# A change to a kernel

A Trainium2 kernel in raw Bass. Each change is traced through the code before it is run; then its result is given, and at the end why.

## The inputs

From the reference program:

~~~python
D_MODEL = 1024
BATCH = 1
SEQ = 512
DEPTH = 2
DEC_BATCH = 8
DEC_SEQ = 1
PAST_LEN = 1024
PAGE_SIZE = 128
N_A_LAYERS = DEPTH // 2
N_B_LAYERS = DEPTH - N_A_LAYERS
RET_HEADS = 4
RET_DK = D_MODEL // RET_HEADS
RET_DV = 2 * RET_DK
RET_CHUNK = 128
ROPE_BASE = 10000.0
DIFF_HEADS = 8
DIFF_DH = D_MODEL // (2 * DIFF_HEADS)
DIFF_W = DIFF_HEADS * 2 * DIFF_DH
Q_BLOCK = 128
REL_BUCKETS = 32
REL_MAX_DIST = 128
FFN_DIM = 2816
LN_EPS = 1e-5
DEEPNORM_ALPHA = (2.0 * DEPTH) ** 0.25
DEEPNORM_BETA = (8.0 * DEPTH) ** -0.25
kernel_name = "yoco_retention_diffattn_decoder_step"
_drawn_inputs = setup_inputs
def setup_inputs(seed: int = 0) -> dict:
    key = jax.random.key(seed)
    ks = jax.random.split(key, 20)
    f32 = jnp.float32
    n_pages = PAST_LEN // PAGE_SIZE
    n_used = DEC_BATCH * n_pages
    n_pool = n_used + n_used // 4
    def nrm(k, shape, scale):
        return jax.random.normal(k, shape, f32) * scale
    perm = jax.random.permutation(ks[5], n_pool)[:n_used]
    return {
        "x_prompt": nrm(ks[0], (BATCH, SEQ, D_MODEL), 1.0),
        "x_sample": nrm(ks[1], (DEC_BATCH, DEC_SEQ, D_MODEL), 1.0),
        "state_ret": nrm(ks[2], (N_A_LAYERS, DEC_BATCH, RET_HEADS, RET_DK, RET_DV), 0.5),
        "cache_k": nrm(ks[3], (n_pool, PAGE_SIZE, DIFF_HEADS, 2 * DIFF_DH), 1.0),
        "cache_v": nrm(ks[4], (n_pool, PAGE_SIZE, DIFF_HEADS, 2 * DIFF_DH), 1.0),
        "page_table": perm.reshape(DEC_BATCH, n_pages).astype(jnp.int32),
        "ln_g": 1.0 + nrm(ks[6], (DEPTH, 3, D_MODEL), 0.02),
        "ln_b": nrm(ks[7], (DEPTH, 3, D_MODEL), 0.02),
        "ffn_w_in": nrm(ks[8], (DEPTH, 2, D_MODEL, 2 * FFN_DIM), D_MODEL ** -0.5),
        "ffn_w_out": nrm(ks[9], (DEPTH, 2, FFN_DIM, D_MODEL), DEEPNORM_BETA * FFN_DIM ** -0.5),
        "ret_w_in": nrm(ks[10], (N_A_LAYERS, D_MODEL, 2 * RET_HEADS * RET_DK + 2 * RET_HEADS * RET_DV), D_MODEL ** -0.5),
        "ret_w_out": nrm(ks[11], (N_A_LAYERS, RET_HEADS * RET_DV, D_MODEL), DEEPNORM_BETA * (RET_HEADS * RET_DV) ** -0.5),
        "w_kv": nrm(ks[12], (D_MODEL, 2 * DIFF_W), D_MODEL ** -0.5),
        "diff_w_q": nrm(ks[13], (N_B_LAYERS, D_MODEL, DIFF_W), D_MODEL ** -0.5),
        "diff_w_o": nrm(ks[14], (N_B_LAYERS, DIFF_W, D_MODEL), DEEPNORM_BETA * DIFF_W ** -0.5),
        "diff_lambda": nrm(ks[15], (N_B_LAYERS, 4, DIFF_DH), 0.1),
        "diff_subln_g": 1.0 + nrm(ks[16], (N_B_LAYERS, 2 * DIFF_DH), 0.02),
        "rel_bias": nrm(ks[17], (REL_BUCKETS, DIFF_HEADS), 0.5),
    }
def setup_inputs(seed=0):
    import zlib
    import numpy as np
    out = dict(_drawn_inputs(seed))
    spreads = {}
    factors = {'diff_subln_g': 65.531}
    for name, (base, spread) in spreads.items():
        noise = np.random.default_rng([zlib.crc32(name.encode()), seed]).standard_normal(out[name].shape)
        drawn = base * np.exp(spread * noise) if base else spread * noise
        out[name] = __import__('jax').numpy.asarray(drawn.astype(out[name].dtype))
    for name, factor in factors.items():
        out[name] = (out[name] * factor).astype(out[name].dtype)
    return out
~~~

## The kernel

This version passes the check below. Parts that the changes do not touch are left out, as marked.

~~~python
import math
from contextlib import ExitStack
import numpy as np
import concourse.bass as bass
from concourse import mybir
F32 = mybir.dt.float32
F32R = mybir.dt.float32r
I32 = mybir.dt.int32
ACT = mybir.ActivationFunctionType
ALU = mybir.AluOpType
AX = mybir.AxisListType
P = 128
D = 1024
SEQ = 512
DEC = 8
T = SEQ + DEC
HALF = T // 2
KT = D // P
FFN = 2816
FT = FFN // P
DEPTH = 2
PAST = 1024
PAGE = 128
NPG = PAST // PAGE
RH = 4
DK = D // RH
DV = 2 * DK
DH = 64
NH = 8
TB = SEQ // P
# ... lines 31 to 35 left out
UC = 256
UK = 8
# ... lines 38 to 41 left out
UB, UNITS = {}, 0
for _name, _nu in STAGES:
    UB[_name] = UNITS
    UNITS += _nu
def trunk_kernel(nc, x_t, w_in, w_out, w_ret_in, w_ret_out, w_q, w_kv, w_o, ln_g, ln_b, state,
# ... lines 47 to 50 left out
    with ctx:
        base = [(nc.sbuf_base + 31) // 32 * 32]
        def at(name, shape, dt, off):
            return nc.alloc_sbuf_tensor_at(name, shape, dt, offset=off)
# ... lines 55 to 60 left out
        def sem(name):
            return ctx.enter_context(nc.semaphore(name))
        WR = new("WR", [P, 2, UK, UC])
        WH = new("WH", [P, 2, UK, UC], F32R)
        WL = new("WL", [P, 2, UK, UC], F32R)
        XH = new("XH", [P, KT, T], F32R)
        XL = new("XL", [P, KT, T], F32R)
        off_hh = base[0]
        HH = new("HH", [P, FT, T], F32R)
        off_hl = base[0]
        HL = new("HL", [P, FT, T], F32R)
        off_x = base[0]
        X = new("X", [P, KT, T])
        off_ft = base[0]
        SG = new("SG", [P, 2, T])
        HF = new("HF", [P, 2, T])
        IDN = new("IDN", [P, P])
        ONES = new("ONES", [P, P])
        LNG = new("LNG", [P, 6, KT])
        LNB = new("LNB", [P, 6, KT])
        COL = new("COL", [P, 16])
        BD = new("BD", [P, NPG, NH, 2])
        BN = new("BN", [P, NH, 2])
        PTAB = new("PTAB", [1, DEC * NPG], I32)
        off_sp = base[0]
        EPS_LN, EPS_1, SUBG, NLAM, LAMW = (COL[:, i:i + 1] for i in range(5))
# ... lines 87 to 106 left out
        RQ = at("RQ", [P, 2, T], F32, off_x)
        RK = at("RK", [P, 2, T], F32, off_x + 4160)
        RT = at("RT", [P, T], F32, off_x + 8320)
        PT = at("PT", [P, 1280], F32, off_x + 10400)
        COS = at("COS", [P, T], F32, off_sp)
        SIN = at("SIN", [P, T], F32, off_sp + 2080)
        SPR = at("SPR", [P, 2, DV], F32, off_sp + 4160)
        V8 = at("V8", [DEC, DV], F32, off_sp + 8256)
        RX = at("RX", [P, 2, T], F32, off_ft)
# ... lines 116 to 131 stand in the diff
        VN = at("VN", [P, NH, DEC], F32, off_sp + 4608)
        ST = at("ST", [P, 16], F32, off_sp + 4864)
        V8D = at("V8D", [DEC, D], F32, off_sp + 4928)
        VS = at("VS", [P, 2, T], F32, off_ft)
        small = [at(f"DS{i}", [P, P], F32, off_ft + 512 * i) for i in range(8)]
        M1, DG, PRD, SN, MB, SUMS, RC, WN = small
        WD = at("WD", [P, DEC, NPG, NH], F32, off_ft + 4160)
        end = max(off_sp + 8256 + DV * 4, off_sp + 4928 + D * 4)
        assert end <= nc.sbuf_usable_end, end - nc.sbuf_usable_end
        PS = ctx.enter_context(nc.psum_tensor("PS", [P, 8, 512], F32))
# ... lines 142 to 144 left out
        half_done = sem("half_done")
        gate_ready = [sem("gate_ready0"), sem("gate_ready1")]
        h_ready = [sem("h_ready0"), sem("h_ready1")]
        hh_ready = sem("hh_ready")
        hl_ready = sem("hl_ready")
# ... lines 150 to 160 left out
        xl_ready = sem("xl_ready")
# ... lines 162 to 174 left out
        g_ready = [sem("g_ready0"), sem("g_ready1")]
# ... lines 176 to 207 left out
        og_lo = sem("og_lo")
# ... lines 209 to 219 left out
        v_out = sem("v_out")
        head_copied = sem("head_copied")
        strip_loaded = [sem("strip_loaded0"), sem("strip_loaded1")]
        sc_done = sem("sc_done")
        ss_ready = sem("ss_ready")
        mx_ready = sem("mx_ready")
        ex_ready = sem("ex_ready")
        rc_ready = sem("rc_ready")
        s0n_ready = sem("s0n_ready")
        ww_ready = sem("ww_ready")
        wtr_done = sem("wtr_done")
        wt_ready = sem("wt_ready")
        pv_done = sem("pv_done")
        of_ready = sem("of_ready")
        pt_loaded = sem("pt_loaded")
        page_loaded = [sem(f"page_loaded{i}") for i in range(4)]
        page_used = [sem(f"page_used{i}") for i in range(4)]
        sca_ready = sem("sca_ready")
# ... lines 238 to 248 left out
        soft_step = sem("soft_step")
        res_done = [sem("res_done0"), sem("res_done1")]
        acc_zero = sem("acc_zero")
        dof_ready = sem("dof_ready")
# ... lines 253 to 259 stand in the diff
        on_lo = sem("on_lo")
        y_out = sem("y_out")
        block = ctx.enter_context(nc.Block())
        def halves(ap):
            return ap.rearrange("p (h c) -> p h c", h=2)
        def tile_ps(c):
# ... lines 266 to 271 stand in the diff
            def load(src, u, r, nk):
                sp.wait_ge(lo_ready, u * 2 + r)
                sp.dma_start(WR[:, r, 0:nk, :], src).then_inc(raw_loaded[r], 16)
            def ffn_loads(n):
                u_in, u_out = UB[f"in{n}"] // 2, UB[f"out{n}"] // 2
                with sp.Fori(0, 11) as i:
                    for r in range(2):
                        load(w_in[bass.ds(i * 2 + (22 * n + r), 1)].rearrange("a p k c -> (a p) k c"),
                             i + u_in, r, UK)
                with sp.Fori(0, 2) as i:
                    for j in range(6):
                        k0 = UK * (j % 3)
                        nk = min(UK, FT - k0)
# ... lines 285 to 326 left out
        def _(pool):
# ... lines 328 to 339 left out
            def strip(h):
                return (bias_rep[bass.ds(h, 1), P - 1:P - 1 + P * (LINE - 1)]
                        .rearrange("a (p c) -> (a p) c", p=P)[:, 0:SEQ])
# ... lines 343 to 376 left out
            pool.wait_ge(half_done, 2 * UB["q"])
            pool.memset(QB[:, :, :, :], 0.0).then_inc(qb_zero, 1)
            for i in range(4):
                pool.wait_ge(k_ready[0], i + 1)
                pool.wait_ge(k_ready[1], i + 1)
                pool.dma_start(k_t[:, bass.ds(i * 2, 2), :], KTT[:, bass.ds(i * 2, 2), :]).then_inc(k_out, 16)
            pool.wait_ge(dvt_ready, 8 * TB // 2)
            for j in range(TB):
                pool.dma_start(v_p[j], VTOK[:, j, :]).then_inc(v_out, 16)
            pool.wait_ge(v8d_ready, 8)
# ... lines 387 to 405 stand in the diff
                pool.wait_ge(strip_loaded[r], 16 * (NH // 2))
                pool.wait_ge(s_out[r], 16 * RH * 4)
            pool.wait_ge(spr_out, 16 * RH)
            pool.wait_ge(k_out, 16 * 4)
            pool.wait_ge(v_out, 16 * (TB + 1))
            pool.wait_ge(v8_out, 16 * RH)
# ... lines 412 to 419 stand in the diff
                    for k in range(nk):
                        for w, a, n in ((WH, xh, 0), (WH, xl, 1), (WL, xh, 2)):
                            for h in range(2):
                                mm = pe.matmul(PS[:, 2 * c + h, 0:HALF], w[:, r, k, c * P:c * P + P],
                                               a[:, k0 + k, h * HALF:(h + 1) * HALF],
                                               start=(first and k == 0 and n == 0),
                                               stop=(last and k == nk - 1 and n == 2))
                    mm.then_inc(half_done, 1)
            def plain(stage, n, ready, base):
                with pe.Fori(0, n // 2) as i:
# ... lines 430 to 445 stand in the diff
                    mm = pe.matmul(PS[:, 4 + h, 0:HALF], ONES[:, :], ACC[:, h * HALF:(h + 1) * HALF],
                                   start=True, stop=True)
                mm.then_inc(mean_ready, 1)
                for d in range(KT):
                    pe.wait_ge(sq_ready, KT * n + d + 1)
                    for h in range(2):
                        mm = pe.matmul(PS[:, 6 + h, 0:HALF], ONES[:, :], SQ[:, d % 2, h * HALF:(h + 1) * HALF],
                                       start=(d == 0), stop=(d == KT - 1))
# ... lines 454 to 465 left out
            pe.wait_ge(xl_ready, KT * 2)
            with pe.Fori(0, RH) as h:
                for j in range(6):
                    free = ((g_ready, 0), (rope_in, 1), (rope_in, 2), (v_ready, 1), (v_ready, 2), (g_ready, 1))[j]
# ... lines 470 to 518 left out
                for g in range(2):
                    mm = pe.matmul(PS[:, 4 + g, 0:HALF], ONES[:, :], RA[:, 1, g * HALF:(g + 1) * HALF],
# ... lines 521 to 523 left out
                pe.wait_ge(ro_ready, h * 4 + 4)
                for e in range(4):
                    pe.wait_ge(rn_sq, h * 4 + e + 1)
                    for g in range(2):
# ... lines 528 to 537 stand in the diff
            ffn(2, 3)
            layer_norm(3)
            pe.wait_ge(xl_ready, KT * 5)
            plain("q", 4, q_ready, 0)
# ... lines 542 to 546 left out
            with pe.Fori(0, 2) as i:
                for r in range(2):
                    unit(i * 2 + (UB["kv"] + 4 + r), r, UK, 0, XH, XL, True, True, (vs_ready, i * 2 + r))
                    for c in range(2):
                        pe.wait_ge(vs_ready[c], i * 2 + (r + 1))
                        pe.wait_ge(dvt_ready, i * 8 + 4 * r + 2 * c)
                        for jb in range(TB):
                            mm = pe.transpose(PS[:, 4 + jb // 2, (jb % 2) * P:(jb % 2 + 1) * P],
                                              VS[:, c, jb * P:(jb + 1) * P], IDN[:, :])
                            if jb % 2:
                                mm.then_inc(dvt_done, 1)
                        pe.wait_ge(v8d_ready, i * 4 + 2 * r + c)
# ... lines 559 to 634 stand in the diff
        @block.scalar
        def _(act):
            def ahead(half_u, r, first=False):
                act.wait_ge(raw_loaded[r], half_u * 16 + 16)
                if not first:
                    act.wait_ge(half_done, half_u * 4 + (2 * r - 2))
                act.activation(WH[:, r, :, :], WR[:, r, :, :], ACT.Copy).then_inc(hi_ready, 1)
            def ffn(n):
                u0 = UB[f"in{n}"] // 2
                with act.Fori(0, 11) as i:
                    for c in range(2):
                        act.wait_ge(half_done, i * 4 + (4 * u0 + c + 1))
                        act.wait_ge(h_ready[c], i + 11 * n)
                        act.activation(halves(SG[:, c, :]), tile_ps(c), ACT.Silu).then_inc(gate_ready[c], 1)
                    ahead(i + (u0 + 1), 0)
                    for c in range(2):
                        act.wait_ge(h_ready[c], i + (11 * n + 1))
                        act.activation(HH[:, bass.ds(i * 2 + c, 1), :].rearrange("p a c -> p (a c)"),
                                       HF[:, c, :], ACT.Copy).then_inc(hh_ready, 1)
# ... lines 654 to 689 left out
            with act.Fori(0, RH) as h:
                for j in range(6):
                    for c in range(2):
                        act.wait_ge(half_done, h * 12 + (4 * ub + 2 * j + c + 1))
                        if j < 2:
                            act.wait_ge(rope_step, h * 12 + 6 * j)
                            act.wait_ge(rn_sqm, h * 4)
                            a = act.activation(halves(RX[:, c, :]), tile_ps(c), ACT.Copy,
                                               scale=1.0 if j == 0 else DK ** -0.5)
# ... lines 699 to 729 left out
                for b in range(DEC):
                    for t in range(2):
                        act.wait_ge(sn_ready, h * 16 + max(0, 2 * b + t - 1))
                        act.activation(TMP[:, t, :], VBC[:, b, :], ACT.Copy,
                                       scale=RK[:, t, SEQ + b:SEQ + b + 1]).then_inc(kv_ready, 1)
# ... lines 735 to 761 left out
            with act.Fori(0, 2) as i:
                for r in range(2):
                    for c in range(2):
                        act.wait_ge(half_done, i * 4 + (4 * uq + 2 * r + c + 1))
# ... lines 766 to 769 left out
            with act.Fori(0, 2) as i:
                for r in range(2):
                    for c in range(2):
                        act.wait_ge(half_done, i * 4 + (4 * uk + 2 * r + c + 1))
# ... lines 774 to 777 left out
            with act.Fori(0, 2) as i:
                for r in range(2):
                    for c in range(2):
                        act.wait_ge(half_done, i * 4 + (4 * uk + 8 + 2 * r + c + 1))
                        kept = i * 4 if r == 0 else i * 4 + (c + 1)
                        act.wait_ge(v8d_done, kept)
                        act.wait_ge(vn_ready, kept)
# ... lines 785 to 826 stand in the diff
                    ahead(i + (u0 + 1), r)
            layer_norm(4)
            ffn(3)
            layer_norm(5)
        @block.vector
        def _(dve):
# ... lines 833 to 837 left out
            def residual(d, pair, c, half, ln, scale, parts=False):
                x = X[:, bass.ds(d, 1), :].rearrange("p a (h c) -> p (a h) c", h=2)
                xf = X[:, bass.ds(d, 1), :].rearrange("p a c -> p (a c)")
                dve.wait_ge(half_done, half)
                if not parts:
                    dve.scalar_tensor_tensor(x, tile_ps(c), scale, x, ALU.mult, ALU.add).then_inc(res_done[c], 1)
                    dve.wait_ge(res_done[c], pair + (4 * ln + 1))
                else:
                    hi = XH[:, bass.ds(d, 1), :].bitcast(F32).rearrange("p a (h c) -> p (a h) c", h=2)
                    lo = XL[:, bass.ds(d, 1), :].bitcast(F32).rearrange("p a c -> p (a c)")
                    dve.scalar_tensor_tensor(x, tile_ps(c), scale, hi, ALU.mult, ALU.add).then_inc(res_done[c], 1)
                    dve.wait_ge(res_done[c], pair + (4 * ln + 1))
                    dve.tensor_tensor(xf, xf, lo, ALU.add).then_inc(y_ready, 1)
                    dve.wait_ge(y_ready, d + (KT * (ln // 4) + 1))
                dve.wait_ge(acc_ready, d + KT * ln)
                dve.tensor_tensor(ACC[:, :], ACC[:, :], xf, ALU.add).then_inc(acc_ready, 1)
            def clear_acc(ln):
                dve.memset(ACC[:, :], 0.0).then_inc(acc_zero, 1)
                dve.wait_ge(acc_zero, ln + 1)
# ... lines 857 to 872 left out
            def ffn(n):
# ... lines 874 to 888 left out
                ln = (0, 2, 3, 5)[n]
# ... lines 890 to 995 left out
            dve.wait_ge(spr_out, 16 * RH)
# ... lines 997 to 1007 left out
            for m in range(2):
                dve.tensor_copy(QB[m * DH:(m + 1) * DH, :, :, m],
                                QT[m * DH:(m + 1) * DH, :, SEQ:T].rearrange("p h b -> p b h")).then_inc(qb_ready, 1)
# ... lines 1011 to 1013 left out
            with dve.Fori(0, 2) as i:
                for r in range(2):
                    for c in range(2):
                        n = 2 * r + c
                        dve.wait_ge(vs_ready[c], i * 2 + (r + 1))
                        dve.tensor_copy(VN[:, bass.ds(i * 4 + n, 1), :].rearrange("p a c -> p (a c)"),
                                        VS[:, c, SEQ:T]).then_inc(vn_ready, 1)
                        for g in range(2):
                            dve.wait_ge(dvt_done, i * 8 + (2 * n + g + 1))
                            dve.tensor_copy(VTOK[:, 2 * g:2 * g + 2, bass.ds(i * 512 + n * P, P)],
                                            PS[:, 4 + g, 0:2 * P].rearrange("p (j e) -> p j e", j=2)
                                            ).then_inc(dvt_ready, 1)
# ... lines 1026 to 1061 stand in the diff
            dve.wait_ge(sca_ready, DEC)
            dve.tensor_reduce(M1[:, :].rearrange("p (b m) -> p b m", b=DEC), SCA[:, :, :, :].rearrange("p b g m -> p b m g"),
                              AX.X, ALU.max).then_inc(pagemax_ready, 1)
            dve.tensor_tensor(PRD[:, 0:DEC * NH].rearrange("p (b h) -> p b h", b=DEC),
                              QT[:, :, SEQ:T].rearrange("p h b -> p b h"), KTT[:, :, SEQ:T].rearrange("p h b -> p b h"),
                              ALU.mult).then_inc(newprod_ready, 1)
            dve.wait_ge(pagemax_turned, 1)
            dve.tensor_reduce(MC, PS[:, 4, 0:P], AX.X, ALU.max).then_inc(soft_step, 1)
            step(1)
            dve.tensor_scalar(DG[:, :], IDN[:, :], MC, None, ALU.mult).then_inc(maxdiag_ready, 1)
            dve.wait_ge(newscore_done, 1)
            sn = SN[:, :].rearrange("p (b h m) -> p b h m", b=DEC, m=2)
            for m in range(2):
                dve.scalar_tensor_tensor(sn[:, :, :, m], PS[:, (6, 2)[m], 0:DEC * NH].rearrange("p (b h) -> p b h", b=DEC),
                                         DH ** -0.5, BN[:, :, m].unsqueeze(1).to_broadcast([P, DEC, NH]),
                                         ALU.mult, ALU.add).then_inc(soft_step, 1)
# ... lines 1078 to 1083 left out
            dve.tensor_tensor(SCA[:, :, :, :], SCA[:, :, :, :], over_pages(MB), ALU.subtract).then_inc(shifted, 1)
            dve.tensor_tensor(SN[:, :], SN[:, :], MB[:, :], ALU.subtract).then_inc(shifted, 1)
            dve.wait_ge(dec_exp, 2)
            dve.tensor_reduce(SUMS[:, :].rearrange("p (b m) -> p b m", b=DEC),
                              SCA[:, :, :, :].rearrange("p b g m -> p b m g"), AX.X, ALU.add).then_inc(pagesum_ready, 1)
            dve.wait_ge(sum_spread, 1)
            dve.tensor_tensor(RC[:, :], PS[:, 7, 0:P], SN[:, :], ALU.add).then_inc(soft_step, 1)
            step(5)
            dve.reciprocal(RC[:, :], RC[:, :]).then_inc(soft_step, 1)
            step(6)
            rc1 = RC[:, :].rearrange("p (x m) -> p x m", m=2)[:, :, 1]
            dve.tensor_scalar(rc1, rc1, NLAM, None, ALU.mult).then_inc(soft_step, 1)
            step(7)
            dve.tensor_tensor(SCA[:, :, :, :], SCA[:, :, :, :], over_pages(RC), ALU.mult).then_inc(soft_step, 1)
            dve.tensor_tensor(SN[:, :], SN[:, :], RC[:, :], ALU.mult).then_inc(soft_step, 1)
            step(9)
            sca = SCA[:, :, :, :].rearrange("p b g (h m) -> p (b g h) m", m=2)
            dve.tensor_tensor(WD[:, :, :, :].rearrange("p b g h -> p (b g h)"), sca[:, :, 0], sca[:, :, 1], ALU.add
# ... lines 1102 to 1112 stand in the diff
                              ).then_inc(new_step, 1)
# ... lines 1114 to 1126 stand in the diff
                for r in range(2):
                    for c in range(2):
                        residual(i * 4 + (2 * r + c), i * 2 + r, c, i * 4 + (4 * u0 + 2 * r + c + 1), 4,
                                 1.0 / ALPHA, True)
# ... lines 1131 to 1163 left out
def kernel(x_prompt, x_sample, state_ret, cache_k, cache_v, page_table, ln_g, ln_b, ffn_w_in, ffn_w_out,
# ... lines 1165 to 1204 left out
    outs = {"y_t": (P, KT, T), "state_p": (RH, P, 2, DV), "state_s": (DEC, RH, P, 2, DV), "k_t": (P, NH, T),
# ... lines 1206 to 1219 left out
~~~

## The check

Each version is built for the chip and then run in the instruction-level simulator with its race detector on. The run must end, and the outputs must be finite and agree with the reference within bounds. A version can fail by a data race, a semaphore race, a deadlock, NaN or inf, wrong values, a read of memory that it has not written, or a refusal by the build. The simulator fills memory that was never written with NaN and refuses most reads of bytes that still belong to an earlier tile. The race detector takes semaphore waits and drains, with what follows from them, as order. Queue order serves between TensorE's matmuls and transposes, except in the row-tile case below; on another engine it does not order a compute instruction's write after an earlier compute instruction's read, whatever the distance. It also counts as data races, when nothing orders them, two engines on one PSUM bank and 32-partition quadrant, reads included; two matmuls from different row tiles of one tiling mode into one bank and quadrant; and two Pool instructions in which different Q7 cores both read or both write the same 16 partitions, the cores being counted from each operand's start partition. A wait on an engine's compute instruction covers its earlier compute instructions. Most reads of SBUF or PSUM bytes last written under another tensor's name are refused, padding included.

## Change 1, to the kernel above

~~~diff
--- before.py
+++ after.py
@@ -116,16 +116,16 @@
         RA = at("RA", [P, 2, T], F32, off_ft + 4160)
         QT = at("QT", [P, NH, T], F32, off_hh)
         KTT = at("KTT", [P, NH, T], F32, off_hh + 16640)
-        WT = at("WT", [P, TB, SEQ], F32, off_hh + 33280)
+        WT = at("WT", [P, 1280], F32, off_hh + 33280)
         STRIP = at("STRIP", [P, 2, SEQ], F32, off_hh + 41472)
         OF = at("OF", [P, NH, T], F32, off_hl)
         o = off_hl + 16640
         VTOK = at("VTOK", [P, TB, D], F32, o)
-        SS = at("SS", [P, 2, SEQ], F32, o + 16384)
-        WW = at("WW", [P, SEQ], F32, o + 20480)
-        QHD = at("QHD", [P, SEQ], F32, o + 22528)
-        KHD = at("KHD", [P, SEQ], F32, o + 24576)
-        VHD = at("VHD", [P, TB, P], F32, o + 26624)
+        SS = [at("SS0", [P, 2, SEQ], F32, o + 16384), at("SS1", [P, 2, SEQ], F32, off_sp + 4928)]
+        QHD = [at("QHD0", [P, SEQ], F32, o + 22528), at("QHD1", [P, SEQ], F32, off_ft + 6208)]
+        KHD = [at("KHD0", [P, SEQ], F32, o + 20480), at("KHD1", [P, SEQ], F32, off_hh + 38400)]
+        VHD = [at("VHD0", [P, TB, P], F32, o + 26624), at("VHD1", [P, TB, P], F32, o + 24576)]
+        RSN = at("RSN", [P, NH, T], F32, off_hh + 16640)
         PG = at("PG", [P, 4, D], F32, off_x)
         SCA = at("SCA", [P, DEC, NPG, 2 * NH], F32, off_sp)
         QB = at("QB", [P, DEC, NH, 2], F32, off_sp + 4096)
@@ -253,7 +253,7 @@
         new_step = sem("new_step")
         on_sq = sem("on_sq")
         on_mm = sem("on_mm")
-        on_step = sem("on_step")
+        on_ln = sem("on_ln")
         on_rs = sem("on_rs")
         on_mul = sem("on_mul")
         on_hi = sem("on_hi")
@@ -266,6 +266,8 @@
             return PS[:, 2 * c:2 * c + 2, 0:HALF]
         def strip_at(jb):
             return sum(SEQ - P * j for j in range(jb))
+        def turned_at(qb):
+            return P * qb * (qb + 1) // 2
         @block.sync
         def _(sp):
             sp.dma_start(X[:, :, :], x_t).then_inc(x_loaded, 16)
@@ -387,19 +389,16 @@
             pool.dma_start(v_s, V8D[:, :]).then_inc(v_out, 16)
             for r in range(2):
                 pool.dma_start(STRIP[:, r, :], strip(r)).then_inc(strip_loaded[r], 16)
-            def head_pair(i, more):
-                for r in range(2):
-                    pool.wait_ge(pv_done, i * 2 + r)
-                    for dst, src in ((QHD[:, :], QT[:, bass.ds(i * 2 + r, 1), 0:SEQ]),
-                                     (KHD[:, :], KTT[:, bass.ds(i * 2 + r, 1), 0:SEQ])):
-                        pool.tensor_copy(dst, src.rearrange("p a c -> p (a c)")).then_inc(head_copied, 1)
-                    pool.tensor_copy(VHD[:, :, :], VTOK[:, :, bass.ds(i * (2 * P) + r * P, P)]
-                                     ).then_inc(head_copied, 1)
-                    if more:
-                        pool.wait_ge(ss_ready, i * 16 + 8 * (r + 1))
-                        pool.dma_start(STRIP[:, r, :], strip(i * 2 + (r + 2))).then_inc(strip_loaded[r], 16)
-            for i in range(NH // 2):
-                head_pair(i, i < NH // 2 - 1)
+            for h in range(NH):
+                r = h % 2
+                if h >= 2:
+                    pool.wait_ge(pv_done, h - 1)
+                pool.tensor_copy(QHD[r][:, :], QT[:, h, 0:SEQ]).then_inc(head_copied, 1)
+                pool.tensor_copy(KHD[r][:, :], KTT[:, h, 0:SEQ]).then_inc(head_copied, 1)
+                pool.tensor_copy(VHD[r][:, :, :], VTOK[:, :, h * P:(h + 1) * P]).then_inc(head_copied, 1)
+                if 1 <= h < NH - 1:
+                    pool.wait_ge(ss_ready, 8 * h)
+                    pool.dma_start(STRIP[:, 1 - r, :], strip(h + 1)).then_inc(strip_loaded[1 - r], 16)
             pool.wait_ge(x_ready, 6 * KT)
             pool.dma_start(y_t, X[:, :, :]).then_inc(y_out, 16)
             for r in range(2):
@@ -412,8 +411,24 @@
             pool.wait_ge(y_out, 16)
         @block.tensor
         def _(pe):
-            def unit(u, r, nk, k0, xh, xl, first, last, free):
+            def unit(u, r, nk, k0, xh, xl, first, last, free, fresh=None):
                 pe.wait_ge(lo_ready, u + 2)
+                if fresh:
+                    for c in range(2):
+                        if first and free:
+                            pe.wait_ge(free[0][c], free[1])
+                    for k in range(nk):
+                        pe.wait_ge(fresh[0], fresh[1] + k + 1)
+                        for c in range(2):
+                            for w, a, n in ((WH, xh, 0), (WH, xl, 1), (WL, xh, 2)):
+                                for h in range(2):
+                                    mm = pe.matmul(PS[:, 2 * c + h, 0:HALF], w[:, r, k, c * P:c * P + P],
+                                                   a[:, k0 + k, h * HALF:(h + 1) * HALF],
+                                                   start=(first and k == 0 and n == 0),
+                                                   stop=(last and k == nk - 1 and n == 2))
+                            if k == nk - 1:
+                                mm.then_inc(half_done, 1)
+                    return
                 for c in range(2):
                     if first and free:
                         pe.wait_ge(free[0][c], free[1])
@@ -430,16 +445,21 @@
                     for r in range(2):
                         unit(i * 2 + (UB[stage] + r), r, UK, 0, XH, XL, True, True, (ready, i * 2 + (base + r)))
             def ffn(n, ln):
-                pe.wait_ge(xl_ready, KT * (ln + 1))
-                with pe.Fori(0, 11) as i:
-                    unit(i * 2 + UB[f"in{n}"], 0, UK, 0, XH, XL, True, True, (h_ready, i + 11 * n))
+                def pair(i, fresh):
+                    unit(i * 2 + UB[f"in{n}"], 0, UK, 0, XH, XL, True, True,
+                         (h_ready, i + 11 * n) if n or not fresh else None, fresh)
                     unit(i * 2 + (UB[f"in{n}"] + 1), 1, UK, 0, XH, XL, True, True, (gate_ready, i + (11 * n + 1)))
-                pe.wait_ge(hl_ready, FT * (n + 1))
-                with pe.Fori(0, 2) as i:
+                pair(0, (xl_ready, KT * ln))
+                with pe.Fori(1, 11) as i:
+                    pair(i, None)
+                def outs(i, fresh):
                     for j in range(6):
                         k0 = UK * (j % 3)
-                        unit(i * 6 + (UB[f"out{n}"] + j), j % 2, min(UK, FT - k0), k0, HH, HL,
-                             j % 3 == 0, j % 3 == 2, (res_done, i * 2 + (4 * ln + j // 3)))
+                        unit(i * 6 + (UB[f"out{n}"] + j), j % 2, min(UK, FT - k0), k0, HH, HL, j % 3 == 0,
+                             j % 3 == 2, (res_done, i * 2 + (4 * ln + j // 3)) if ln or not fresh else None,
+                             (hl_ready, FT * n + k0) if fresh and j < 3 else None)
+                outs(0, True)
+                outs(1, False)
             def layer_norm(n):
                 pe.wait_ge(acc_ready, KT * (n + 1))
                 for h in range(2):
@@ -528,10 +548,10 @@
                         mm = pe.matmul(PS[:, 6 + g, 0:HALF], ONES[:, :], RX[:, e % 2, g * HALF:(g + 1) * HALF],
                                        start=(e == 0), stop=(e == 3))
                     mm.then_inc(rn_sqm, 1)
-            pe.wait_ge(og_lo, 4 * RH)
-            with pe.Fori(0, 4) as i:
+            for i in range(4):
                 for r in range(2):
-                    unit(i * 2 + (UB["ret_out"] + r), r, UK, UK * r, HH, HL, r == 0, r == 1, (res_done, i + 4))
+                    unit(i * 2 + (UB["ret_out"] + r), r, UK, UK * r, HH, HL, r == 0, r == 1, (res_done, i + 4),
+                         (og_lo, UK * r) if i == 0 else None)
             layer_norm(1)
             ffn(1, 2)
             layer_norm(2)
@@ -559,76 +579,91 @@
                         pe.transpose(PS[0:DEC, 6, 0:P], VS[:, c, SEQ:T], IDN[:, :]).then_inc(v8d_done, 1)
             pe.wait_ge(qb_ready, 2)
             pe.wait_ge(v8d_ready, 8)
-            with pe.Fori(0, NH // 2) as i:
-                for r in range(2):
-                    pe.wait_ge(head_copied, i * 6 + 3 * r + 3)
-                    for qb in range(TB):
-                        n = qb + 4 * r
-                        kw = (qb + 1) * P
-                        pe.wait_ge(ss_ready, i * 16 + 2 * n)
-                        for m in range(2):
-                            mm = pe.matmul(PS[:, 4 + m, 0:kw], QHD[m * DH:(m + 1) * DH, qb * P:(qb + 1) * P],
-                                           KHD[m * DH:(m + 1) * DH, 0:kw], start=True, stop=True)
-                        mm.then_inc(sc_done, 1)
-                        for pg in (2 * qb, 2 * qb + 1):
-                            pe.wait_ge(page_loaded[pg % 4], i * 64 + 32 * r + 16 * (pg // 4) + 16)
-                            if pg == 0:
-                                pe.wait_ge(sca_ready, i * 2 + r)
-                            for hd in range(NH):
-                                mm = pe.matmul(PS[:, 0, pg * 16 + 2 * hd:pg * 16 + 2 * hd + 2],
-                                               PG[:, pg % 4, hd * P:(hd + 1) * P],
-                                               QB[:, bass.ds(i * 2 + r, 1), hd, :].rearrange("p a m -> p (a m)"),
-                                               start=True, stop=True)
-                            mm.then_inc(page_used[pg % 4], 1)
-                        pe.wait_ge(ww_ready, i * 8 + n + 1)
-                        pe.wait_ge(wt_ready, i * 8 + n)
+            def scores(i, part, n):
+                r, qb = n // TB, n % TB
+                kw = (qb + 1) * P
+                if qb == 0:
+                    pe.wait_ge(head_copied, i * 6 + (12 * part + 3 * r + 3))
+                pe.wait_ge(ss_ready, i * 16 + (32 * part + 2 * max(n - 1, 0)))
+                for m in range(2):
+                    mm = pe.matmul(PS[:, (4, 2)[n % 2] + m, 0:kw], QHD[r][m * DH:(m + 1) * DH, qb * P:(qb + 1) * P],
+                                   KHD[r][m * DH:(m + 1) * DH, 0:kw], start=True, stop=True)
+                mm.then_inc(sc_done, 1)
+            def k_pages(i, r, a, pages):
+                for pg in pages:
+                    pe.wait_ge(page_loaded[pg % 4], i * 128 + (64 * r + 32 * a + 16 * (pg // 4) + 16))
+                    if pg == 0:
+                        pe.wait_ge(sca_ready, i * 4 + max(0, 2 * r + a - 1))
+                    for hd in range(NH):
+                        mm = pe.matmul(PS[:, a, pg * 16 + 2 * hd:pg * 16 + 2 * hd + 2],
+                                       PG[:, pg % 4, hd * P:(hd + 1) * P],
+                                       QB[:, bass.ds(i * 4 + (2 * r + a), 1), hd, :].rearrange("p a m -> p (a m)"),
+                                       start=True, stop=True)
+                    mm.then_inc(page_used[pg % 4], 1)
+            def v_pages(i, r, a, pages):
+                for pg in pages:
+                    pe.wait_ge(page_loaded[pg % 4], i * 128 + (64 * r + 32 * a + 16 * (pg // 4) + 16 + 16 * 16))
+                    if pg == 0:
+                        pe.wait_ge(dof_ready, i * 4 + max(0, 2 * r + a - 1))
+                    for hd in range(NH):
+                        mm = pe.matmul(PS[:, a, hd:hd + 1], PG[:, pg % 4, hd * P:(hd + 1) * P],
+                                       WD[:, bass.ds(i * 4 + (2 * r + a), 1), pg, hd:hd + 1].rearrange("p a m -> p (a m)"),
+                                       start=(pg == 0 and hd == 0), stop=(pg == NPG - 1),
+                                       skip_group_check=True)
+                    mm.then_inc(page_used[pg % 4], 1)
+            def heads(part, pages):
+                with pe.Fori(0, NH // 4) as i:
+                    scores(i, part, 0)
+                    for n in range(2 * TB):
+                        r, qb = n // TB, n % TB
+                        if n + 1 < 2 * TB:
+                            scores(i, part, n + 1)
+                        pages(i, r, qb // 2, range(4 * (qb % 2), 4 * (qb % 2) + 4))
+                        pe.wait_ge(ww_ready, i * 8 + (16 * part + n + 1))
+                        pe.wait_ge(wt_ready, i * 8 + (16 * part + n))
                         for kb in range(qb + 1):
-                            mm = pe.transpose(PS[:, 6, kb * P:(kb + 1) * P], WW[:, kb * P:(kb + 1) * P], IDN[:, :])
+                            mm = pe.transpose(PS[:, 6, kb * P:(kb + 1) * P], SS[n % 2][:, 0, kb * P:(kb + 1) * P],
+                                              IDN[:, :])
                         mm.then_inc(wtr_done, 1)
-                    pe.wait_ge(wt_ready, i * 8 + 4 * r + 4)
-                    pe.wait_ge(of_ready, i * 2 + r)
-                    for kb in range(TB):
-                        mm = pe.matmul(PS[:, 7, kb * P:SEQ], VHD[:, kb, :], WT[:, kb, kb * P:SEQ],
-                                       start=(kb == 0), stop=(kb == TB - 1))
-                    mm.then_inc(pv_done, 1)
+                        if qb == TB - 1:
+                            pe.wait_ge(wt_ready, i * 8 + (16 * part + n + 1))
+                            pe.wait_ge(of_ready, i * 2 + (4 * part + r))
+                            for q in range(TB):
+                                for kb in range(q + 1):
+                                    mm = pe.matmul(PS[:, 7, q * P:(q + 1) * P], VHD[r][:, kb, :],
+                                                   WT[:, turned_at(q) + kb * P:turned_at(q) + (kb + 1) * P],
+                                                   start=(kb == 0), stop=(kb == q))
+                            mm.then_inc(pv_done, 1)
+            heads(0, k_pages)
             pe.wait_ge(pagemax_ready, 1)
-            pe.wait_ge(ss_ready, 8 * NH)
+            pe.wait_ge(ss_ready, 4 * NH)
             pe.transpose(PS[:, 4, 0:P], M1[:, :], IDN[:, :]).then_inc(pagemax_turned, 1)
             pe.wait_ge(maxdiag_ready, 1)
             pe.matmul(PS[:, 5, 0:P], ONES[:, :], DG[:, :], start=True, stop=True).then_inc(max_spread, 1)
             pe.wait_ge(newprod_ready, 1)
-            pe.wait_ge(wt_ready, 4 * NH)
+            pe.wait_ge(wt_ready, 2 * NH)
             for m in range(2):
                 mm = pe.matmul(PS[:, (6, 2)[m], 0:DEC * NH], ONES[m * DH:(m + 1) * DH, :],
                                PRD[m * DH:(m + 1) * DH, 0:64], start=True, stop=True)
             mm.then_inc(newscore_done, 1)
             pe.wait_ge(pagesum_ready, 1)
-            pe.wait_ge(of_ready, NH)
+            pe.wait_ge(of_ready, NH // 2)
             pe.matmul(PS[:, 7, 0:P], ONES[:, :], SUMS[:, :], start=True, stop=True).then_inc(sum_spread, 1)
             pe.wait_ge(wd_ready, 1)
-            with pe.Fori(0, DEC // 2) as i:
-                for r in range(2):
-                    pe.wait_ge(dof_ready, i * 2 + r)
-                    for pg in range(NPG):
-                        pe.wait_ge(page_loaded[pg % 4], i * 64 + 32 * r + (16 * (pg // 4) + 16 + 16 * 16))
-                        for hd in range(NH):
-                            mm = pe.matmul(PS[:, r, hd:hd + 1], PG[:, pg % 4, hd * P:(hd + 1) * P],
-                                           WD[:, bass.ds(i * 2 + r, 1), pg, hd:hd + 1].rearrange("p a m -> p (a m)"),
-                                           start=(pg == 0 and hd == 0), stop=(pg == NPG - 1),
-                                           skip_group_check=True)
-                        mm.then_inc(page_used[pg % 4], 1)
+            heads(1, v_pages)
+            pe.wait_ge(of_ready, NH)
+            pe.wait_ge(ss_ready, 8 * NH)
+            pe.wait_ge(wt_ready, 4 * NH)
             for d in range(NH):
                 pe.wait_ge(on_sq, d + 1)
-                if d >= 1:
-                    pe.wait_ge(on_rs, d)
+                if d >= 2:
+                    pe.wait_ge(on_ln, d - 1)
                 for g in range(2):
-                    mm = pe.matmul(PS[:, 6 + g, 0:HALF], ONES[:, :], SG[:, d % 2, g * HALF:(g + 1) * HALF],
+                    mm = pe.matmul(PS[:, (6, 4)[d % 2] + g, 0:HALF], ONES[:, :], SG[:, d % 2, g * HALF:(g + 1) * HALF],
                                    start=True, stop=True)
                 mm.then_inc(on_mm, 1)
-            pe.wait_ge(on_lo, NH)
-            with pe.Fori(0, 2) as i:
-                for r in range(2):
-                    unit(i * 2 + (UB["o"] + r), r, UK, 0, HH, HL, True, True, (res_done, i * 2 + (4 * 4 + r)))
+            for j in range(4):
+                unit(UB["o"] + j, j % 2, UK, 0, HH, HL, True, True, (res_done, 4 * 4 + j), (on_lo, 0) if j == 0 else None)
             layer_norm(4)
             ffn(3, 5)
             layer_norm(5)
@@ -785,42 +820,46 @@
                         a = act.activation(halves(VS[:, c, :]), tile_ps(c), ACT.Copy)
                         a.then_inc(vs_ready[c], 1)
                     ahead(i + (uk + 3), r)
-            with act.Fori(0, NH // 2) as i:
-                for r in range(2):
-                    for qb in range(TB):
-                        n = qb + 4 * r
-                        kw = (qb + 1) * P
-                        act.wait_ge(mx_ready, i * 8 + n + 1)
-                        for m in range(2):
-                            act.activation(SS[:, m, 0:kw], SS[:, m, 0:kw], ACT.Exp, bias=ST[:, m:m + 1],
-                                           accum_out=ST[:, 2 + m:3 + m]).then_inc(ex_ready, 1)
-                        act.wait_ge(wtr_done, i * 8 + n + 1)
+            def exps(i, part, n):
+                kw = (n % TB + 1) * P
+                o = 8 * (n % 2)
+                act.wait_ge(mx_ready, i * 8 + (16 * part + n + 1))
+                for m in range(2):
+                    act.activation(SS[n % 2][:, m, 0:kw], SS[n % 2][:, m, 0:kw], ACT.Exp, bias=ST[:, o + m:o + m + 1],
+                                   accum_out=ST[:, o + 2 + m:o + 3 + m]).then_inc(ex_ready, 1)
+            def heads(part):
+                with act.Fori(0, NH // 4) as i:
+                    exps(i, part, 0)
+                    for n in range(2 * TB):
+                        r, qb = n // TB, n % TB
+                        if n + 1 < 2 * TB:
+                            exps(i, part, n + 1)
+                        act.wait_ge(wtr_done, i * 8 + (16 * part + n + 1))
                         if qb == 0:
-                            act.wait_ge(pv_done, i * 2 + r)
-                        act.activation(WT[:, 0:qb + 1, qb * P:(qb + 1) * P],
-                                       PS[:, 6, 0:kw].rearrange("p (k c) -> p k c", c=P), ACT.Copy).then_inc(wt_ready, 1)
-                    act.wait_ge(pv_done, i * 2 + r + 1)
-                    act.activation(OF[:, bass.ds(i * 2 + r, 1), 0:SEQ].rearrange("p a c -> p (a c)"), PS[:, 7, :],
-                                   ACT.Copy).then_inc(of_ready, 1)
+                            act.wait_ge(pv_done, i * 2 + (4 * part + r))
+                        act.activation(WT[:, turned_at(qb):turned_at(qb + 1)], PS[:, 6, 0:(qb + 1) * P], ACT.Copy
+                                       ).then_inc(wt_ready, 1)
+                        if qb == TB - 1:
+                            act.wait_ge(pv_done, i * 2 + (4 * part + r + 1))
+                            act.activation(OF[:, bass.ds(i * 2 + (4 * part + r), 1), 0:SEQ]
+                                           .rearrange("p a c -> p (a c)"), PS[:, 7, :], ACT.Copy).then_inc(of_ready, 1)
+            heads(0)
             act.wait_ge(shifted, 1)
             act.activation(SCA[:, :, :, :], SCA[:, :, :, :], ACT.Exp).then_inc(dec_exp, 1)
             act.wait_ge(shifted, 2)
             act.activation(SN[:, :], SN[:, :], ACT.Exp).then_inc(dec_exp, 1)
-            act.wait_ge(new_step, 2)
+            heads(1)
             for d in range(NH):
-                if d >= 2:
-                    act.wait_ge(on_mm, d - 1)
-                act.activation(SG[:, d % 2, :], OF[:, d, :], ACT.Square).then_inc(on_sq, 1)
                 act.wait_ge(on_mm, d + 1)
-                if d >= 2:
-                    act.wait_ge(on_mul, d - 1)
-                act.activation(halves(HF[:, d % 2, :]), PS[:, 6:8, 0:HALF], ACT.Ln, bias=EPS_1,
-                               scale=1.0 / (2 * DH)).then_inc(on_step, 1)
-                act.wait_ge(on_step, d + 1)
-                act.activation(HF[:, d % 2, :], HF[:, d % 2, :], ACT.Exp, scale=-0.5).then_inc(on_rs, 1)
-            for d in range(NH):
-                act.wait_ge(on_mul, d + 1)
-                act.activation(HH[:, d, :], OF[:, d, :], ACT.Copy).then_inc(on_hi, 1)
+                act.activation(halves(RSN[:, d, :]), PS[:, (6, 4)[d % 2]:(6, 4)[d % 2] + 2, 0:HALF], ACT.Ln, bias=EPS_1,
+                               scale=1.0 / (2 * DH)).then_inc(on_ln, 1)
+            for d in range(NH + 1):
+                if d < NH:
+                    act.wait_ge(on_ln, d + 1)
+                    act.activation(RSN[:, d, :], RSN[:, d, :], ACT.Exp, scale=-0.5).then_inc(on_rs, 1)
+                if d >= 1:
+                    act.wait_ge(on_mul, d)
+                    act.activation(HH[:, d - 1, :], OF[:, d - 1, :], ACT.Copy).then_inc(on_hi, 1)
             u0 = UB["o"] // 2
             with act.Fori(0, 2) as i:
                 for r in range(2):
@@ -1026,36 +1065,56 @@
                         dve.wait_ge(v8d_done, i * 4 + (n + 1))
                         dve.tensor_copy(V8D[:, bass.ds(i * 512 + n * P, P)], PS[0:DEC, 6, 0:P]).then_inc(v8d_ready, 1)
                     ahead(i + (uk + 3), r)
-            with dve.Fori(0, NH // 2) as i:
-                for r in range(2):
-                    dve.wait_ge(strip_loaded[r], i * 16 + 16)
-                    for qb in range(TB):
-                        n = qb + 4 * r
-                        kw = (qb + 1) * P
-                        j0 = SEQ - kw
-                        dve.wait_ge(sc_done, i * 8 + (n + 1))
-                        dve.wait_ge(ww_ready, i * 8 + n)
-                        for m in range(2):
-                            dve.scalar_tensor_tensor(SS[:, m, 0:kw], PS[:, 4 + m, 0:kw], DH ** -0.5,
-                                                     STRIP[:, r, j0:j0 + kw], ALU.mult, ALU.add).then_inc(ss_ready, 1)
-                        dve.wait_ge(ss_ready, i * 16 + (2 * n + 2))
-                        dve.tensor_reduce(ST[:, 0:2], SS[:, :, 0:kw], AX.X, ALU.max, negate=True).then_inc(mx_ready, 1)
-                        dve.wait_ge(ex_ready, i * 16 + (2 * n + 2))
-                        dve.reciprocal(ST[:, 4:6], ST[:, 2:4]).then_inc(rc_ready, 1)
-                        dve.wait_ge(rc_ready, i * 16 + (2 * n + 1))
-                        dve.tensor_tensor(ST[:, 6:7], ST[:, 5:6], NLAM, ALU.mult).then_inc(rc_ready, 1)
-                        dve.tensor_scalar(SS[:, 0, 0:kw], SS[:, 0, 0:kw], ST[:, 4:5], None, ALU.mult
-                                          ).then_inc(s0n_ready, 1)
-                        dve.wait_ge(rc_ready, i * 16 + (2 * n + 2))
-                        dve.wait_ge(s0n_ready, i * 8 + (n + 1))
-                        dve.wait_ge(wtr_done, i * 8 + n)
-                        dve.scalar_tensor_tensor(WW[:, 0:kw], SS[:, 1, 0:kw], ST[:, 6:7], SS[:, 0, 0:kw],
-                                                 ALU.mult, ALU.add).then_inc(ww_ready, 1)
-                    dve.wait_ge(page_used[3], i * 4 + (2 * r + 2))
-                    dve.scalar_tensor_tensor(
-                        SCA[:, bass.ds(i * 2 + r, 1), :, :].rearrange("p a g m -> p (a g m)"), PS[:, 0, 0:P],
-                        DH ** -0.5, BD[:, :, :, :].rearrange("p g h m -> p (g h m)"), ALU.mult, ALU.add
-                    ).then_inc(sca_ready, 1)
+            dve.wait_ge(v_out, 16 * (TB + 1))
+            def biased(i, part, n):
+                r, qb = n // TB, n % TB
+                kw = (qb + 1) * P
+                j0 = SEQ - kw
+                ss = SS[n % 2]
+                if qb == 0:
+                    dve.wait_ge(strip_loaded[r], i * 16 + (32 * part + 16))
+                dve.wait_ge(sc_done, i * 8 + (16 * part + n + 1))
+                dve.wait_ge(wtr_done, i * 8 + (16 * part + max(n - 1, 0)))
+                for m in range(2):
+                    dve.scalar_tensor_tensor(ss[:, m, 0:kw], PS[:, (4, 2)[n % 2] + m, 0:kw], DH ** -0.5,
+                                             STRIP[:, r, j0:j0 + kw], ALU.mult, ALU.add).then_inc(ss_ready, 1)
+                dve.wait_ge(ss_ready, i * 16 + (32 * part + 2 * n + 2))
+                dve.tensor_reduce(ST[:, 8 * (n % 2):8 * (n % 2) + 2], ss[:, :, 0:kw], AX.X, ALU.max, negate=True
+                                  ).then_inc(mx_ready, 1)
+            def weights(i, part, n):
+                kw = (n % TB + 1) * P
+                o = 8 * (n % 2)
+                ss = SS[n % 2]
+                dve.wait_ge(ex_ready, i * 16 + (32 * part + 2 * n + 2))
+                dve.reciprocal(ST[:, o + 4:o + 6], ST[:, o + 2:o + 4]).then_inc(rc_ready, 1)
+                dve.wait_ge(rc_ready, i * 16 + (32 * part + 2 * n + 1))
+                dve.tensor_tensor(ST[:, o + 6:o + 7], ST[:, o + 5:o + 6], NLAM, ALU.mult).then_inc(rc_ready, 1)
+                dve.tensor_scalar(ss[:, 0, 0:kw], ss[:, 0, 0:kw], ST[:, o + 4:o + 5], None, ALU.mult
+                                  ).then_inc(s0n_ready, 1)
+                dve.wait_ge(rc_ready, i * 16 + (32 * part + 2 * n + 2))
+                dve.wait_ge(s0n_ready, i * 8 + (16 * part + n + 1))
+                dve.scalar_tensor_tensor(ss[:, 0, 0:kw], ss[:, 1, 0:kw], ST[:, o + 6:o + 7], ss[:, 0, 0:kw],
+                                         ALU.mult, ALU.add).then_inc(ww_ready, 1)
+            def k_scores(i, r, a):
+                dve.wait_ge(page_used[3], i * 8 + (4 * r + 2 * a + 2))
+                dve.scalar_tensor_tensor(
+                    SCA[:, bass.ds(i * 4 + (2 * r + a), 1), :, :].rearrange("p a g m -> p (a g m)"), PS[:, a, 0:P],
+                    DH ** -0.5, BD[:, :, :, :].rearrange("p g h m -> p (g h m)"), ALU.mult, ALU.add
+                ).then_inc(sca_ready, 1)
+            def v_sums(i, r, a):
+                dve.wait_ge(page_used[3], i * 8 + (4 * r + 2 * a + 2 + 2 * DEC))
+                dve.tensor_copy(OF[:, :, bass.ds(i * 4 + (SEQ + 2 * r + a), 1)].rearrange("p h a -> p (h a)"),
+                                PS[:, a, 0:NH]).then_inc(dof_ready, 1)
+            def heads(part, sequence_done):
+                with dve.Fori(0, NH // 4) as i:
+                    biased(i, part, 0)
+                    for n in range(2 * TB):
+                        if n + 1 < 2 * TB:
+                            biased(i, part, n + 1)
+                        weights(i, part, n)
+                        if n % 2:
+                            sequence_done(i, n // TB, (n % TB) // 2)
+            heads(0, k_scores)
             MC = COL[:, 10:11]
             def step(n):
                 dve.wait_ge(soft_step, n)
@@ -1102,11 +1161,7 @@
                               ).then_inc(wd_ready, 1)
             snx = SN[:, :].rearrange("p (x m) -> p x m", m=2)
             dve.tensor_tensor(WN[:, 0:DEC * NH], snx[:, :, 0], snx[:, :, 1], ALU.add).then_inc(soft_step, 1)
-            with dve.Fori(0, DEC // 2) as i:
-                for r in range(2):
-                    dve.wait_ge(page_used[3], i * 4 + (2 * r + 2 + 2 * DEC))
-                    dve.tensor_copy(OF[:, :, bass.ds(i * 2 + (SEQ + r), 1)].rearrange("p h a -> p (h a)"),
-                                    PS[:, r, 0:NH]).then_inc(dof_ready, 1)
+            heads(1, v_sums)
             step(10)
             own = M1[:, 0:DEC * NH].rearrange("p (h b) -> p h b", b=DEC)
             dve.tensor_tensor(own, WN[:, 0:DEC * NH].rearrange("p (b h) -> p h b", b=DEC), VN[:, :, :], ALU.mult
@@ -1114,13 +1169,21 @@
             dve.wait_ge(new_step, 1)
             dve.wait_ge(dof_ready, DEC)
             dve.tensor_tensor(OF[:, :, SEQ:T], OF[:, :, SEQ:T], own, ALU.add).then_inc(new_step, 1)
+            dve.wait_ge(of_ready, NH)
+            dve.wait_ge(new_step, 2)
             for d in range(NH):
-                dve.wait_ge(on_rs, d + 1)
-                dve.scalar_tensor_tensor(OF[:, d, :], OF[:, d, :], SUBG, HF[:, d % 2, :], ALU.mult, ALU.mult
-                                         ).then_inc(on_mul, 1)
-            for d in range(NH):
-                dve.wait_ge(on_hi, d + 1)
-                dve.tensor_tensor(HL[:, d, :], OF[:, d, :], HH[:, d, :].bitcast(F32), ALU.subtract).then_inc(on_lo, 1)
+                if d >= 2:
+                    dve.wait_ge(on_mm, d - 1)
+                dve.tensor_tensor(SG[:, d % 2, :], OF[:, d, :], OF[:, d, :], ALU.mult).then_inc(on_sq, 1)
+            for d in range(NH + 1):
+                if d < NH:
+                    dve.wait_ge(on_rs, d + 1)
+                    dve.scalar_tensor_tensor(OF[:, d, :], OF[:, d, :], SUBG, RSN[:, d, :], ALU.mult, ALU.mult
+                                             ).then_inc(on_mul, 1)
+                if d >= 1:
+                    dve.wait_ge(on_hi, d)
+                    dve.tensor_tensor(HL[:, d - 1, :], OF[:, d - 1, :], HH[:, d - 1, :].bitcast(F32), ALU.subtract
+                                      ).then_inc(on_lo, 1)
             clear_acc(4)
             u0 = UB["o"] // 2
             with dve.Fori(0, 2) as i:
~~~

### Trace

1. The diff in order.
 - Overlays: `WT` becomes `[P, 1280]`; `SS`, `QHD`, `KHD`, `VHD` are doubled; `WW` goes; `RSN` lies on `KTT`'s bytes.
 - Semaphore `on_ln` replaces `on_step`; `turned_at` is added.
 - Pool: one loop over 8 heads, with strips one head ahead.
 - PE: `unit` gains `fresh` (one wait per k tile); `ffn` uses it through `pair` and `outs`; `ret_out` and `o` use it too. Scores alternate banks 4/5 and 2/3, pages use banks 0/1, heads run in two parts.
 - ACT and DVE: `exps` and `biased` run one block ahead; page sums alternate banks; the final norm goes through `RSN`, with squares on DVE.

2. Bytes of the overlays. `WT` ends at 33280+5120 = 38400, where `KHD1` starts; that ends at 40448, below `STRIP` at 41472. From `o`: `SS0` 16384–20480, `KHD0` to 22528, `QHD0` to 24576, `VHD1` to 26624, `VHD0` to 28672, so 45312 of `HL`'s 45760. `WD` ends at off_ft+6208; `QHD1` ends at 8256, under 8320. `ST` is 16 wide and offsets 0 and 8 use up to index 14. `SS1` covers `V8D` exactly (4928–9024). Is `V8D` still being sent out? `dve.wait_ge(v_out, 16 * (TB + 1))` waits for all five DMAs, 80. No overlap remains open there.

3. Pool heads. h=0 and h=1 copy at once; h=2 waits `pv_done` 1, h=7 waits 6. PE asks `head_copied` 3, 6, 9, ..., 24. At h=1, `ss_ready` 8 means head 0 has read `STRIP[0]`, and strip 2 goes there; h=6 loads strip 7. Each slot receives four loads, 64, as the final wait asks. The head 2 copies precede the `ss_ready` 16 wait, so PE is not held by it.

4. Attention pipeline. For n=0 PE scores into 4/5, then n=1 into 2/3. Score n waits for `ss_ready` of 2(n-1), which covers block n-2, its bank's last reader. DVE `biased(n+1)` waits `wtr_done` n, so the transpose of n-1 has left its `SS` slot. ACT issues `exps(n+1)` before evacuating block n from bank 6, and PE transposes n only after `wt_ready` n. Is there a cycle? At n=3 PE issues score 4, transposes 3, waits `wt_ready` 4; ACT needs `mx_ready` 5 from `biased(4)`, which needs score 4 and `wtr_done` 3, both available. It progresses. At i=1, n=0 the base waits are 16 and 8, both complete.

5. Pages. Sequence s = 4i+2r+a waits `page_loaded` at 32s+16 and 32s+32; V adds 256. DVE reads after `page_used[3]` 2s+2. PE waits `sca_ready` s-1 for the bank used at s-2; at i=1, s=4 it waits 4, stricter but reachable, since DVE finished its n=7 turn without needing sequence 4. V products follow `wd_ready`, behind which DVE has read banks 0–7.

6. PV product: `turned_at` gives 0, 128, 384, 768, 1280. Each q starts its own group in bank 7, one after another. By the Trainium skill's "PSUM — Partial Sum Buffer", a start clears written-bits and not data, so finished q columns survive. Values hold.

7. Final norm. DVE squares after `of_ready` 8 and `new_step` 2; `SG` slot d waits `on_mm` d-1; PE's bank pair waits `on_ln` d-1. `RSN` is written by ACT, exponentiated after `on_ln`, read after `on_rs`. Readers of `KTT` on Pool and DVE precede. The `k_t` output DMA also reads `KTT`; whether a wait on `k_out` precedes `RSN` depends on lines left out, and is left open. Stage `o` starts behind `on_lo` 1, which covers earlier DVE reads of banks 0–3.

8. `ffn` input. `pair(0, ...)` drops `h_ready` only for n=0, where the dropped value is 11·0 = 0. Its k waits run KT·ln+1 to KT·ln+8. For i=1 to 10 the old waits stand. Nothing is lost.

9. `ffn` output. The free operand is `(res_done, i * 2 + (4 * ln + j // 3)) if ln or not fresh else None`. For the first FFN, DVE's table `(0, 2, 3, 5)[n]` gives ln=0. `outs(0, True)` then passes `None` for all six j. By hand, the values dropped are 0 for j=0, 1, 2 and 1 for j=3, 4, 5. `unit` only looks at it when `first`, thus j=0 (value 0, harmless) and j=3 (value 1, a real wait).

10. What does j=3 write? `first` is true and `fresh` is `None` because `fresh and j < 3` fails. Its first matmul has start set into `PS[:, 0, 0:HALF]`, and c=1 goes to banks 2 and 3. Those banks hold the finished sums of j=0..2, which DVE reads in `residual` (`tile_ps(c)`, counted by `res_done[c]`). Only `res_done[c] >= 1` said that the read was over.

11. Does another wait close it? The one left is `pe.wait_ge(lo_ready, u + 2)`. ACT's `ahead` waits `half_done` at `half_u * 4 + (2 * r - 2)`, that is 2u-2: unit u's weights may be prepared as soon as unit u-2 is done. For j=3 that is after j=1, whereas the residual read needs j=2's `half_done`. The printed loops also call `ahead` for two units on after serving a unit, so j=3's low part belongs after j=1. DVE's own output loop is left out, but the printed pattern puts no residual before that increment. `hl_ready` is not waited at j=3.

12. Could PE timing hide it? PE goes straight from j=2 to j=3, while DVE only begins on j=2's `half_done`. The same skill page says TensorE writing a bank against a VectorE read in the same quadrant collides. `outs(1, False)` and ln of 2, 3, 5 keep the wait, so the hole is one unit in the first FFN.

13. Weighing: the unordered write of banks 0–3 at j=3 of the first FFN lies early and needs no unlucky schedule for a detector of missing order. The `k_out` question is later and undecided. Forecast: a data race on PSUM between the j=3 matmuls and the DVE residual read.

Verdict before the run: it fails with a data race (chance of passing: 6 in 100).

### Result

The version failed with a data race.

~~~text
PsumBankConflict: PSUM bank conflict (core 0): PE WRITE(PS) and the earlier DVE READ(PS) both use PSUM bank 0, partitions 0-31, and nothing orders them: the earlier instruction is DVE instruction #83 and engine PE is only synchronized with DVE instructions through #82.
Prior Instruction I-14594 : DVE TensorTensor wait:S[hl_ready]>=R[DVE_tmp_14591] out=[dt.float32@HF_58_set:[[1040, 128], [1, 520]]] in=[dt.float32@SG_57_set:[[1040, 128], [1, 520]], dt.float32@PS_set:[[4096, 128], [512, 2], [1, 260]]] op=AluOpType.mult  update:S[h_ready0]++1
Current Instruction I-1744 :  PE Matmult wait:S[hl_ready]>=1 out=[dt.float32@PS_set:[[4096, 128], [1, 260]]] in=[dt.float32r@HH_54_set:[[11440, 128], [1, 260]], dt.float32r@WH_50_set:[[4096, 128], [1, 128]]] start_tensor_calc=True stop_tensor_calc=False tile_size=(128, 128) tile_position=(0, 0) 
~~~

## Trying a fix

The PE line, `hl_ready` >= 1 with start set into bank 0, is `outs(0, True)`, j=0, k=0 of the first FFN. DVE #83 multiplies `SG` by banks 0 and 1 and raises `h_ready0`; PE is ordered only through #82. The old `FT * (n + 1)` wait on `hl_ready` covered all eleven products. `(hl_ready, FT * n + k0)` at 1 vouches for one HL tile, while the last gated pair may still be read; `res_done` never counts these reads. PE needs `h_ready[c]` at 11(n+1) in every FFN, keeping the per-tile waits. Steps 9-11's dropped j=3 wait is a further missing reader wait. `ret_out` lost its full `og_lo` wait: two `g_ready` counts per head are likely, so 8. `RSN` overwrites `KTT` with no printed `k_out` wait.

~~~diff
--- before.py
+++ after.py
@@ -457,6 +457,8 @@
                         k0 = UK * (j % 3)
                         unit(i * 6 + (UB[f"out{n}"] + j), j % 2, min(UK, FT - k0), k0, HH, HL, j % 3 == 0,
-                             j % 3 == 2, (res_done, i * 2 + (4 * ln + j // 3)) if ln or not fresh else None,
+                             j % 3 == 2, (res_done, i * 2 + (4 * ln + j // 3)) if ln or not fresh or j == 3 else None,
                              (hl_ready, FT * n + k0) if fresh and j < 3 else None)
+                for c in range(2):
+                    pe.wait_ge(h_ready[c], 11 * (n + 1))
                 outs(0, True)
                 outs(1, False)
@@ -549,4 +551,6 @@
                                        start=(e == 0), stop=(e == 3))
                     mm.then_inc(rn_sqm, 1)
+            for c in range(2):
+                pe.wait_ge(g_ready[c], 2 * RH)
             for i in range(4):
                 for r in range(2):
@@ -850,4 +854,5 @@
             act.activation(SN[:, :], SN[:, :], ACT.Exp).then_inc(dec_exp, 1)
             heads(1)
+            act.wait_ge(k_out, 16 * 4)
             for d in range(NH):
                 act.wait_ge(on_mm, d + 1)
~~~

Both `h_ready` waits put every gated product before the first output matmul, and j=3 again waits for `res_done` 1. The `h_ready` count is the one the next FFN already expects, so no deadlock should follow there. The `g_ready` total of 8 is inferred from the printed slot table; were it lower, PE would hang. `k_out` reaches 64 independently of ACT. The doubled attention buffers have not yet been run and may hide another race. Chance of passing: 66 in 100.

The patched version passed the check.

The run confirms the patch as a whole; no hunk was tested alone, and the patched version was not run on a chip. The `h_ready` waits cure the reported fault and give up only the overlap of the first output matmuls with the last products. The old `hl_ready` wait covered 22 products, eleven in each bank pair, not eleven in all. The `g_ready` total of 8 rests on left-out lines, and no run shows that this wait was needed. The one printed `k_out` wait, Pool's `pool.wait_ge(k_out, 16 * 4)`, stands after the `y_t` DMA, too late for `RSN`. "`k_out` reaches 64 independently of ACT" is false as worded: Pool waits for `half_done` before the `k_t` DMAs, and those matmuls use the `WH` that ACT writes; what holds is that `k_out` needs nothing that ACT does after the added wait. The added ACT wait may be more order than needed: DVE waits for all of `v_out` before its heads, those DMAs follow the `k_t` DMAs on Pool's queue, and within one ring a later packet's write comes after an earlier packet's read.

## Why change 1 failed

A count on one tile of `HL` vouches for what DVE issued before that count, not for reads that DVE makes of the same banks later. Before the change, `pe.wait_ge(hl_ready, FT * (n + 1))`, 22 for the first FFN, protected these lines. The Trainium skill's "PSUM — Partial Sum Buffer" says that a TensorE write against a VectorE read of one bank and quadrant raises PSUM_COLLISION and gives wrong data, so a chip is exposed if the two overlap; a chip was not run.

The trace in hindsight. Right outcome by a wrong first cause: the trace blamed j=3, but the message shows j=0. Step 9 is right about the dropped `res_done` value at j=0; no step asked whether `hl_ready` 1 covers DVE's last products there. Step 12 is false in "the hole is one unit in the first FFN": j=0 of every FFN lacked an `h_ready` wait, since its `res_done` value counts earlier residuals. No step checked `ret_out`, where the old `og_lo` wait for 16 was split in the same way, to 1 at the first tile; the patched version adds `g_ready` 8 there, though no run reported a fault at that place. Step 7 is right that `on_lo` 1 covers the earlier DVE reads of banks 0–3; its `k_out` doubt was reported by neither run, and the added wait leaves it unsettled whether the order was there already. That j=3 lost its `res_done` wait follows from the printed PE lines; that `lo_ready` does not close the hole of step 10 rests on DVE's output loop, which is left out; the failing run stopped before it, and the patched version restores that wait. Step 11 leaned partly on left-out DVE lines.

To carry over. When one full-count wait before a PE stage is split into per-tile waits, list every bank reader the full count covered, and check that the first matmul into each bank is still ordered after that bank's last reader.
